# A change to a kernel

A Trainium2 kernel in Tile. Each change is traced through the code before it is run; then its result is given, and at the end why.

## The inputs

From the reference program:

~~~python
D_MODEL = 1024
BATCH = 1
SEQ = 1024
DEPTH = 2
GRID_W = 64
CTX_LEN = 256
MIX_WIDTH = D_MODEL
GROUP_WIDTH = MIX_WIDTH // 4
Q_BLOCK = 128
ROPE_BASE = 10000.0
EPS = 1e-6
MLA_HEADS = 4
MLA_NOPE = 64
MLA_ROPE = 32
MLA_V = GROUP_WIDTH // MLA_HEADS
MLA_Q_RANK = 192
MLA_KV_RANK = 128
GQA_HEADS = 4
GQA_KV_HEADS = 2
GQA_HEAD_DIM = GROUP_WIDTH // GQA_HEADS
SSM_GROUP = 16
SSM_GROUPS = GROUP_WIDTH // SSM_GROUP
SSM_STATE = 64
HY_WIDTH = GROUP_WIDTH
HY_ORDER = 2
HY_EMB = 33
HY_BANDS = (HY_EMB - 1) // 2
HY_HIDDEN = 64
HY_CONV = 3
HY_FAST_DECAY = 0.3
HY_SLOW_DECAY = 1.5
HY_DECAY_TARGET = 1e-2
MLA_COLS = MLA_Q_RANK + MLA_KV_RANK + MLA_ROPE + GROUP_WIDTH
GQA_COLS = (GQA_HEADS + 2 * GQA_KV_HEADS) * GQA_HEAD_DIM + GROUP_WIDTH
SSM_COLS = 2 * GROUP_WIDTH
HY_COLS = (HY_ORDER + 1) * HY_WIDTH + GROUP_WIDTH
IN_COLS = MLA_COLS + GQA_COLS + SSM_COLS + HY_COLS
kernel_name = 'hybrid_parallel_group_dit_block'
~~~

The reference program's inputs, by name, type and shape:

~~~text
x: float32 [1, 1024, 1024]
c: float32 [1, 1024]
ctx: float32 [1, 256, 1024]
c_ctx: float32 [1024]
w_mod: float32 [2, 1024, 3072]
b_mod: float32 [2, 3072]
g_pre: float32 [2, 1024]
g_post: float32 [2, 1024]
w_in: float32 [2, 1024, 2912]
w_out: float32 [2, 1024, 1024]
mla_g_cq: float32 [2, 192]
mla_w_uq: float32 [2, 192, 384]
mla_g_ckv: float32 [2, 128]
mla_w_ukv: float32 [2, 128, 512]
gqa_g_q: float32 [2, 64]
gqa_g_k: float32 [2, 64]
ssm_lambda_re: float32 [2, 2, 16, 64]
ssm_lambda_im: float32 [2, 2, 16, 64]
ssm_log_step: float32 [2, 2, 16]
ssm_b_re: float32 [2, 2, 16, 64, 16]
ssm_b_im: float32 [2, 2, 16, 64, 16]
ssm_c_re: float32 [2, 2, 16, 16, 64]
ssm_c_im: float32 [2, 2, 16, 16, 64]
ssm_d: float32 [2, 256]
ssm_glu_w: float32 [2, 256, 256]
ssm_glu_b: float32 [2, 256]
hy_conv_w: float32 [2, 3, 768]
hy_conv_b: float32 [2, 768]
hy_f_w1: float32 [2, 33, 64]
hy_f_b1: float32 [2, 64]
hy_f_freq1: float32 [2, 64]
hy_f_w2: float32 [2, 64, 64]
hy_f_b2: float32 [2, 64]
hy_f_freq2: float32 [2, 64]
hy_f_w3: float32 [2, 64, 1024]
hy_bias: float32 [2, 2, 256]
~~~

## The kernel

This version passes the check below. Parts that the changes do not touch are left out, as marked.

~~~python
import math
from contextlib import ExitStack
from functools import partial
import numpy as np
import concourse.bass as bass
import concourse.tile as tile
from concourse import mybir
from concourse._compat import with_exitstack
F32 = mybir.dt.float32
F32R = mybir.dt.float32r
I32 = mybir.dt.int32
AF = mybir.ActivationFunctionType
# ... lines 13 to 88 left out
def _layout(I):
# ... lines 90 to 115 left out
    L["w_qkv"] = blocks([cs[i * 128:(i + 1) * 128] for i in range(7)])
# ... lines 117 to 150 left out
class K:
    def __init__(self, tc, A, out):
        self.tc, self.nc, self.A, self.out = tc, tc.nc, A, out
# ... lines 154 to 157 left out
    def load(self, out, in_):
        out, in_ = (x.bitcast(F32) if x.dtype == F32R else x for x in (out, in_))
        return self.nc.sync.dma_start(out=out, in_=in_)
# ... lines 161 to 196 left out
    def setup(self, es):
# ... lines 198 to 201 left out
        self.dram = es.enter_context(tc.tile_pool(name="dram", bufs=1, space=DRAM))
# ... lines 203 to 226 left out
    def mod_block(self, l, P, blk):
        ps = self.f("mps")
        for k in range(8):
            hi, lo = self.wload(self.A["w_mod"][l, blk, :, k], [128, 512], *((self.wp, 2) if k % MA == MA - 1 else (P, MB)), (self.nc.vector, self.nc.gpsimd, self.nc.vector)[k % MC])
# ... lines 231 to 251 left out
    def mod_steps(self, P, feed, l, blk):
# ... lines 253 to 270 left out
    def mod_cols(self, l, P):
# ... lines 272 to 277 left out
        def put(blk, ms):
# ... lines 279 to 281 left out
            k = blk % 2 * 4
            dst = (shf if blk < 2 else scl)[:, k:k + 4, :]
            self.tt(dst, pt, bt[:, blk * 4:blk * 4 + 4].unsqueeze(2).to_broadcast([128, 4, 2]), ADD)
            if blk >= 2:
                self.stt(dst, dst, 1.0, gp[:, k:k + 4].unsqueeze(2).to_broadcast([128, 4, 2]), ADD, MUL)
        return scl, shf, put
    def modulation(self, l, P):
        scl, shf, put = self.mod_cols(l, P)
        for blk in range(4):
            put(blk, self.mod_block(l, P, blk))
        return scl, shf
    def mod_gates(self, l, steps):
        gD = self.mg = self.dram.tile([4, 1024], F32, name=f"modg{l}")
        for blk in range(2):
            for ms in steps(l, 4 + blk):
                if ms is not None:
                    self.later.append(partial(self.store, gD[:, blk * 512:(blk + 1) * 512], ms))
                yield
    def mod_next(self, l, steps, P):
        *self.mod, put = self.mod_cols(l, P)
        for blk in range(4):
            for ms in steps(l, blk):
                if ms is not None:
                    self.later.append(partial(put, blk, ms))
                yield
    def gate_rows(self, l, n, P, R):
        A = self.A
        self.gt = []
        for which in range(n):
            g = P.tile([128, 1024], F32, name=f"gt{which}")
            self.load(g, A["g_post"][l].partition_broadcast(128))
            self.gt.append(g)
            for h in (slice(0, 512), slice(512, 1024)):
                mg = R.tile([5, 512], F32, tag="owr", name="mg", bufs=4)
                self.load(mg[0:4, :], self.mg[:, h])
                self.load(mg[4:5, :], A["b_modg"][l][:, h])
                def put(which=which, g=g, h=h, mg=mg):
                    ps = self.f("gps")
                    self.mm(ps, self.sel[:, which:which + 1].to_broadcast([5, 128]), mg)
                    self.tt(g[:, h], ps, g[:, h], MUL)
                self.later.append(put)
                yield
    def load_x(self, dst, i):
        A = self.A
        if i < 8:
            self.load(dst, A["x"].rearrange("(c t) d -> t c d", t=8)[i])
        else:
            v = A["ctx"].rearrange("(c t) d -> t c d", t=8)
            for q in range(4):
                self.load(dst[q * 32:(q + 1) * 32, :], v[4 * (i - 8) + q])
    def xn_tile(self, P, xt, xn, junk):
        ss = P.tile([128, 1], F32, tag="ss", name="ss", bufs=3)
        self.act(junk, xt, AF.Square, accum_out=ss)
        rs = P.tile([128, 1], F32, tag="rs", name="rs", bufs=3)
        self.rsqrt(rs, ss, 1, 1.0 / 1024)
        self.ts(xn, xt, rs)
    def norm_cols(self, P, tiles, xns, scl, shf, hh, hl, hb=2):
        w = 0 if tiles[0] < 8 else 1
        n = 128 * len(tiles)
        c0 = tiles[0] * 128
        for k in range(0, 8, 2):
            ps = self.b1("xps").rearrange("p (k n) -> p k n", k=2)
            h = P.tile([128, 2, n], F32, tag="h32", name="h32", bufs=hb)
            for j in range(2):
                for q, xn in enumerate(xns):
                    self.tr(ps[:, j, q * 128:(q + 1) * 128], xn[:, (k + j) * 128:(k + j + 1) * 128])
            for j in range(2):
                a, b = scl[:, k + j, w:w + 1], shf[:, k + j, w:w + 1]
                if k % 4:
                    self.ts(h[:, j], ps[:, j], a, b)
                else:
                    self.act(h[:, j], ps[:, j], AF.Identity, scale=a, bias=b)
            hi = hh[:, k:k + 2, c0:c0 + n]
            self.nc.vector.tensor_copy(hi, h)
            self.lo(hl[:, k:k + 2, c0:c0 + n], h, hi, self.nc.gpsimd)
    def wload(self, src, shape, P, bufs, eng):
        raw = P.tile(shape, F32, tag="wraw", name="wraw", bufs=bufs)
        hi, lo = (self.wp.tile(shape, F32R, tag="w" + t, name="w" + t, bufs=4) for t in ("hi", "lo"))
        self.load(raw, src)
        self.nc.scalar.copy(hi, raw)
        self.lo(lo, raw, hi, eng)
        return hi, lo
    def wblock(self, src):
        w = [self.wload(src[:, h * 4:h * 4 + 4, :], [128, 4, 128], self.wp, 2, self.nc.gpsimd) for h in range(2)]
        return tuple(lambda k, i=i: w[k // 4][i][:, k % 4, :] for i in (0, 1))
    def inproj_cols(self, src, n, sink, step=512):
        hi, lo = self.wblock(src)
        c0 = 0
        while c0 < n:
            m = min(step if c0 else 512, n - c0)
            ps = self.f("ipc")
            c = slice(c0, c0 + m)
            for k in range(8):
                self.mm3(ps[:, :m], (hi(k), lo(k)), (self.hh[:, k, c], self.hl[:, k, c]), k == 0, k == 7)
            sink(ps, c0, m)
            c0 += m
    def inproj_raw(self, src, n, dst, P):
        def sink(ps, c0, m):
            o = P.tile([128, 512], F32, tag="ipo", name="ipo", bufs=3)
            self.nc.scalar.copy(o[:, :m], ps[:, :m])
# ... lines 382 to 389 stand in the diff
            self.store(self.qkvD[:, blk, c0:c0 + m], o[:, :m])
            if blk not in self.SUMS:
                return
            r, s, k, d = self.SUMS[blk]
            sq = P.tile([128, 512], F32, tag="ipo", name="sq", bufs=3)
            self.act(sq[:r, :m], ps[:r, :m], AF.Square)
            late.extend((sq, t) for t in range(m // 128))
            if m == 512:
                return
            nt = len(late)
            q = ps[:, 384:384 + nt * k].rearrange("p (t k) -> p t k", k=k)
            for i, (sq, t) in enumerate(late):
                self.mm(q[:, i], sq[:r, t * 128:t * 128 + 128], self.bsel[:r, s:s + k], i == 0, i == nt - 1)
            late.clear()
            i1 = (c0 + m) // 128
            dst = self.rs[:, i1 - nt:i1, d:d + k]
            if blk == 6:
# ... lines 407 to 413 stand in the diff
            self.act(th[:, :m], ps[:, :m], AF.Tanh, scale=0.5)
            self.stt(th[:, :m], th[:, :m], 1.0, ps[:, :m], ADD, MUL)
            self.store(self.gD[:, g, c0:c0 + m], th[:, :m])
        self.inproj_cols(self.A["w_col"][l, 8 + g], n, sink)
    def sin_layer(self, P, pss, fr, fb, n, h):
        a = P.tile([128, n], F32, tag="fdec", name="fa")
        for c, ps in pss:
            self.act(a[:, c], ps, AF.Identity, scale=fr, bias=fb)
        q = P.tile([128, n], F32, tag="hfilt", name="fq", bufs=2)
        self.ts(q, a, 1.0 / (2 * math.pi), MAGIC, MUL, ADD)
        self.ts(q, q, -MAGIC, None, ADD)
        c1 = 6.28125
        c2 = 0.0019350051879882812
        c3 = 2 * math.pi - c1 - c2
        for c in (c1, c2, c3):
            self.stt(a, q, -c, a, MUL, ADD)
        pi = 3.1415925
        self.ts(a, a, pi, -pi, ALU.min, ALU.max)
        self.act(h, a, AF.Sin)
        return h
    def half_dft8(self, P, A, B, dst, sub):
        W = 128
        tt, stt = self.tt, self.stt
        g = P.tile([128, 2, W], F32, tag="hg", name="hg")
        s = P.tile([128, 4, W], F32, tag="hs", name="hs")
        O = P.tile([128, 3, W], F32, tag="ho", name="ho")
        tt(g, A[:, 0:2], A[:, 2:4], ADD)
        tt(s[:, 1:4:2], A[:, 0:2], A[:, 2:4], SUB)
        tt(dst[:, 0, :], g[:, 0, :], g[:, 1, :], ADD)
        tt(dst[:, 4, :], g[:, 0, :], g[:, 1, :], SUB)
        stt(s[:, 0, :], s[:, 3, :], R2, B[:, 0, :], MUL, ADD)
        stt(s[:, 2, :], s[:, 3, :], -R2, B[:, 0, :], MUL, ADD)
        tt(O[:, 1, :], B[:, 1, :], B[:, 3, :], SUB)
        f = g[:, 0]
        tt(f, B[:, 1, :], B[:, 3, :], ADD)
        stt(O[:, 0, :], f, R2, B[:, 2, :], MUL, ADD)
        stt(O[:, 2, :], f, R2, B[:, 2, :], MUL, SUB)
        a, b = (SUB, ADD) if sub else (ADD, SUB)
        tt(dst[:, 1:4, :], s[:, 0:3], O, a)
        tt(dst[:, 7:4:-1, :], s[:, 0:3], O, b)
    def filters(self, l, P, ctx):
        nc, A = self.nc, self.A
        nz = 640 if ctx else 512
        zz = P.tile([66, nz], F32, tag="hfilt", name="zz", bufs=2)
        self.load(zz, A["z"][:, :nz])
        w1 = P.tile([66, 128], F32, name="fw1")
        w2 = P.tile([128, 128], F32, name="fw2")
        w3 = P.tile([128, 1024], F32, name="fw3")
        nc.vector.memset(w1, 0.0)
        nc.vector.memset(w2, 0.0)
        par = P.tile([128, 4], F32, name="fpar")
        self.load(par, A["f_par"][l])
        for th in range(2):
            q = slice(th * 64, th * 64 + 64)
            self.load(w1[th * 33:th * 33 + 33, q], A["f_w1"][l])
            self.load(w2[q, q], A["f_w2"][l])
        fb = P.tile([128, 2], F32, name="fb")
        self.tt(fb, par[:, 0:2], par[:, 2:4], MUL)
        raw = P.tile([128, 1024], F32, tag="hfilt", name="fw3r", bufs=2)
        for th in range(2):
            self.load(raw[th * 64:th * 64 + 64, :], A["f_w3"][l])
        w3v, raw = (x.rearrange("p (o d x c) -> p o d x c", o=2, d=2, x=2) for x in (w3, raw))
        for d, op in enumerate((ADD, SUB)):
            self.tt(w3v[:, :, d], raw[:, :, 0], raw[:, :, 1], op)
        bias = P.tile([128, 4], F32, name="hbias")
        self.load(bias, A["hy_bias"][l].rearrange("p o h -> p (o h)"))
        ff = P.tile([128, 2, 8, 128], F32, tag="fdft", name="fff")
        self.load(ff, A["dftf"])
        nf = P.tile([128, 2, 4, 128], F32, name="fnf")
        self.ts(nf, ff[:, :, 4:8], -1.0)
        h = zz
        for i, w in enumerate((w1, w2)):
            pss = []
            for c in (slice(0, 512), slice(512, nz))[:1 + ctx]:
                ps = self.a("fps")[:, :c.stop - c.start]
                self.mm(ps, w, h[:, c])
                pss.append((c, ps))
            h = P.tile([128, nz], F32, tag=("kt", "fh")[i], name="fh")
            self.sin_layer(P, pss, par[:, 2 + i:3 + i], fb[:, i:i + 1], nz, h)
            yield
        out = []
        for kind in range(1 + ctx):
# ... lines 496 to 503 left out
            def build(hf, o):
# ... lines 505 to 509 left out
                for q in range(0, nt, 2):
                    for ks in ((0,), (1,)) if kind else ((0, 1),):
                        ps = self.a("hps").rearrange("p (k d c) -> p k d c", k=2, d=2)[:, :len(ks)]
                        for x, k in enumerate(ks):
                            th, c0 = (k, 512) if kind else divmod((q + k) * 128, 512)
                            r = slice(th * 64, th * 64 + 64)
                            self.mm(ps[:, x], h[r, c0:c0 + 128], w3v[r, o, :, hf, :])
                        e = slice(q + ks[0], q + ks[-1] + 1)
# ... lines 518 to 538 left out
                p0, d0 = pp[0:1, 0, :], dd[0:1, 0, :]
                self.tt(d0, p0, d0, ADD)
# ... lines 541 to 543 left out
                self.tt(p0, d0, br[0:1, :128], ADD)
# ... lines 545 to 627 left out
    def short_conv(self, out, x, cw, cb, n):
        self.act(out, x, AF.Identity, scale=cw[:, 1:2], bias=cb)
        for tap, o, y in ((0, (slice(1, 8), slice(0, n)), (slice(0, 7), slice(0, n))),
                          (0, (slice(0, 1), slice(1, n)), (slice(7, 8), slice(0, n - 1))),
                          (2, (slice(0, 7), slice(0, n)), (slice(1, 8), slice(0, n))),
                          (2, (slice(7, 8), slice(0, n - 1)), (slice(0, 1), slice(1, n)))):
# ... lines 634 to 646 left out
    def long_conv(self, P, src, kd, last, sink):
# ... lines 648 to 665 left out
        gens = [spectrum(slice(i, i + self.HW)) for i in range(0, 128, self.HW)]
# ... lines 667 to 671 left out
        for h in range(2):
# ... lines 673 to 681 left out
            sink(h, po)
            yield
        yield
    def hyena(self, l, P, hyD, kD, sc):
# ... lines 686 to 691 left out
        for hf in range(2):
# ... lines 693 to 709 left out
            def gate(x):
                def sink(h, po):
                    t = slice(h * 4, h * 4 + 4)
                    self.tt(x[:, t], po, x[:, t], MUL)
                return sink
# ... lines 715 to 777 left out
        nc, A = self.nc, self.A
# ... lines 779 to 945 left out
    def ssm_tables(self, l, P, poles):
        nc, A = self.nc, self.A
# ... lines 948 to 955 left out
        for d in range(2):
            r = slice(d * 64, d * 64 + 64)
# ... lines 958 to 964 left out
        for gc in range(4):
            gs = slice(gc * G, gc * G + G)
# ... lines 967 to 1015 left out
        for x, tag in enumerate(("sE", "sF")):
            gx = slice(x * 8, x * 8 + 8)
# ... lines 1018 to 1025 left out
    def ssm(self, l, P, uD, yD, tabs, ctx):
# ... lines 1027 to 1034 left out
        def readout(gc):
            gs = slice(gc * G, gc * G + G)
# ... lines 1037 to 1043 left out
        for x in range(2):
            gx = slice(x * 8, x * 8 + 8)
            src = uD[:, x].rearrange("(g h) n -> h g n", h=16)
            for t in range(8):
                r = slice(t * 16, t * 16 + 16)
                self.load(U[r, gx, 32:160], src[:, :, t * 128:t * 128 + 128])
                self.load(U[r, gx, 0:32], src[:, :, 1024 + t * 32:1056 + t * 32])
        def drive(gc):
            gs = slice(gc * G, gc * G + G)
# ... lines 1053 to 1068 left out
        def scan(gc, tb, D, rt):
# ... lines 1070 to 1082 left out
            f, b = slice(0, 64), slice(64, 128)
# ... lines 1084 to 1092 left out
        def read(gc, V, Fm, mt):
            gs = slice(gc * G, gc * G + G)
# ... lines 1095 to 1101 left out
            if gc % 4 == 3:
                x = gc // 4
                gx = slice(x * 8, x * 8 + 8)
                dst = yD[:, x].rearrange("(g h) n -> h g n", h=16)
                for t in range(8):
                    r = slice(t * 16, t * 16 + 16)
# ... lines 1108 to 1121 left out
    def ssm_finish(self, l, P, uD, yD, ctx):
        nc, A = self.nc, self.A
# ... lines 1124 to 1129 left out
        dd = P.tile([128, 2], F32, name="sdd")
        self.load(dd, A["ssm_d"][l])
        for c0 in range(0, N, 256):
            n = min(256, N - c0)
            c = slice(c0, c0 + n)
            z = P.tile([128, 2, 256], F32, tag="sz", name="sz")[:, :, :n]
            for hf in range(2):
                y = P.tile([128, 256], F32, tag="sgy", name="sgy", bufs=2)[:, :n]
                g = P.tile([128, 256], F32, tag="sgg", name="sgg", bufs=2)[:, :n]
                self.load(y, yD[:, hf, c])
                self.load(g, uD[:, hf, c])
                self.stt(y, g, dd[:, hf:hf + 1], y, MUL, ADD)
                self.act(g, y, AF.Square)
                self.ts(g, g, 0.044715, 1.0, MUL, ADD)
                self.tt(g, g, y, MUL)
                self.act(g, g, AF.Tanh, scale=0.7978845608028654)
                self.stt(z[:, hf], g, 1.0, y, ADD, MUL)
                yield
            for hf in range(2):
                cs = slice(hf * 128, hf * 128 + 128)
                ps = self.b1("sglu")[:, :n]
                for k in range(2):
                    self.mm(ps, gw[:, k, cs], z[:, k], k == 0, k == 1)
                th = P.tile([128, 256], F32, tag="sth", name="sth", bufs=2)[:, :n]
                self.act(th, ps, AF.Tanh, scale=0.25, bias=gb[:, hf:hf + 1])
                self.stt(th, th, 1.0, z[:, hf], ADD, MUL)
                self.store(self.mixD[:, 4 + hf, c], th)
                yield
    CHUNKS = ((0, 256), (256, 256), (512, 256), (768, 256), (1024, 256))
    def split(self, P, ps, tag, bufs=3):
        r, n = ps.shape
        t = P.tile([128, 2, 256], F32R, tag=tag, name="sp", bufs=bufs)[:r, :, :n]
        self.nc.scalar.copy(t[:, 0], ps)
        self.lo(t[:, 1], ps, t[:, 0])
        return t
    def put_v(self, P, dst, i, v, nh):
        m = 4 // nh
        t = P.tile([128, 4, 128], F32R, tag="pv", name="pv", bufs=2).rearrange("p (m h) d -> p m h d", m=m)
        self.nc.scalar.copy(t[:, :, :, 0:64], v)
        self.lo(t[:, :, :, 64:128], v, t[:, :, :, 0:64])
        for a in range(m):
            self.store(dst[:, i + a, :, 0:128], t[:, a])
            self.store(dst[:, i + a, :, 128:192], t[:, a, :, 0:64])
    def split_w(self, W, src, shape, name):
        hi = W.tile(shape, F32R, name=name + "h")
        lo = W.tile(shape, F32R, name=name + "l")
        raw = W.tile([128, shape[1]], F32, tag="pv", name="swr", bufs=2)
        self.load(raw, src)
        self.nc.scalar.copy(hi, raw)
        self.lo(lo, raw, hi, self.nc.gpsimd)
        return hi, lo
    def prep(self, l, W, nq):
        nc, A = self.nc, self.A
        def dram(nm, shape):
            return self.dram.tile(shape, F32, name=f"{nm}{l}")
        self.gP, self.gV = dram("gP", [3, 128, 2, 1280]), dram("gV", [128, 10, 2, 192])
        self.mQ, self.mK = dram("mQ", [2, 128, 2, 1280]), dram("mK", [2, 128, 2, 1280])
        self.mS, self.mR = dram("mS", [128, 2, 1280]), dram("mR", [32, 2, 1280])
        self.mV = dram("mV", [128, 10, 4, 192])
        self.nrs = self.cp.tile([128, 10, 8], F32, tag="nrs", name="nrs")
        def const(nm, shape, src):
            t = W.tile(shape, F32, name=nm)
            self.load(t, src)
            return t
        eps = const("eps", [128, 8], A["eps"].partition_broadcast(128))
        g = const("gqk", [128, 2, 2], A["gqk"][l])
        gq, gk = const("mgq", [128, 2], A["g_cq"][l]), const("mgk", [128, 1], A["g_ckv"][l])
        uq = self.split_w(W, A["w_uq"][l, :128], [128, 512], "uq0")
        raw = W.tile([128, 512], F32, tag="pv", name="swr", bufs=2)
        self.load(raw, A["w_uq"][l, 128:])
        u1 = W.tile([128, 512], F32R, name="uq1")
        nc.scalar.copy(u1, raw)
        self.lo(u1[64:128], raw[64:128], u1[64:128], nc.gpsimd)
        uk = self.split_w(W, A["w_ukv"][l], [128, 512], "ukv")
        self.tt(self.rs, self.rs, eps.unsqueeze(1).to_broadcast([128, 10, 8]), ADD)
        self.tt(self.rs, self.rs, self.nhalf[:, 0:8].unsqueeze(1).to_broadcast([128, 10, 8]), ALU.pow, nc.gpsimd)
        self.ts(self.nrs, self.rs, -1.0)
        for c0, n in self.CHUNKS:
            c = slice(c0, c0 + n)
            i0, nt = c0 // 128, n // 128
# ... lines 1210 to 1216 stand in the diff
            kr = W.tile([32, 2, 256], F32, tag="pkr", name="pkr")
            self.load(kr, self.qkvD[64:128, 6, c].rearrange("(s i) n -> i s n", s=2))
            if lat:
                y = W.tile([128, 3, 256], F32, tag="py", name="py")
                for s in range(4):
                    self.load(y[s * 32:s * 32 + 32, p0:], self.qkvD[(s ^ 1) * 32:(s ^ 1) * 32 + 32, p0:3, c])
                rg = W.tile([128, 2, 256], F32, tag="prg", name="prg")
                self.load(rg, A["rope"][:, 0:2, c])
                rp = W.tile([128, 2, 256], F32, tag="prg", name="prp")
                self.load(rp, A["rope"][:, 2:4, c])
            def temp():
                return W.tile([128, 256], F32, tag="pR", name="pR", bufs=2)
            def rotate(p):
                gi = p // 2
                R = temp()
                if not lat:
                    self.act(R, x[:, p], scale=g[:, 0, gi:gi + 1])
                    return R
                self.stt(R, x[:, p], g[:, 0, gi:gi + 1], rg[:, 0], MUL, MUL)
                self.stt(y[:, p], y[:, p], g[:, 1, gi:gi + 1], rg[:, 1], MUL, MUL)
                self.tt(R, R, y[:, p], ADD, nc.gpsimd)
                return R
            rT = W.tile([8, 256], F32, tag="prT", name="prT")[:, :n]
            ps = self.b("prt")[:8, :n]
            for j in range(nt):
                self.tr(ps[:, j * 128:j * 128 + 128], self.rs[:, i0 + j])
            nc.scalar.copy(rT, ps)
            bc = self.b("pbc").rearrange("p (i n) -> p i n", i=2)
            for h in range(2):
                self.mm(bc[h * 64:h * 64 + 64, 0], self.ident[:8, 4 + h:5 + h].to_broadcast([8, 64]), rT, True, False)
            self.mm(bc[:, 1], self.ident[:8, 7:8].to_broadcast([8, 128]), rT, False, True)
            self.stt(x[:, 5], x[:, 5], gk, bc[:, 1], MUL, MUL)
            t = self.split(W, x[:, 5], "mck", 1)
            CK = (t[:, 0], t[:, 1])
            CQ = []
            if need_q:
                for a in range(2):
                    v = x[:, 4 + 2 * a]
                    self.act(v, v, scale=gq[:, a:a + 1])
                    t = self.split(W, v, f"mcq{a}", 1)
                    CQ.append((t[:, 0], t[:, 1]))
            def up(ps, s):
                self.mm3(ps, (uq[0][:, s], uq[1][:, s]), CQ[0], True, False)
                self.mm(ps, u1[:, s], CQ[1][0], False, False)
                self.mm(ps, u1[:64, s], CQ[1][1][:64], False, True)
            R = rotate(2)
            self.tt(R, R, bc[:, 0], MUL)
            self.store(self.gP[2, :, :, c], self.split(W, R, "psp"))
            for p in range(2 if need_q else 0):
                self.store(self.gP[p, :, :, c], self.split(W, rotate(p), "psp"))
            for i in range(0, nt, 2):
                ps = self.b1("gv")[:, :256].rearrange("p (i c) -> p i c", i=2)
                for j in range(2):
                    self.tr(ps[:, j], x[:, 3, (i + j) * 128:(i + j + 1) * 128])
                self.put_v(W, self.gV, i0 + i, ps.rearrange("p i (h d) -> p i h d", h=2), 2)
            for i in range(nt):
                ps = self.b1("mv")[:, :256]
                t = slice(i * 128, i * 128 + 128)
                self.mm3(ps, (CK[0][:, t], CK[1][:, t]), (uk[0][:, 256:512], uk[1][:, 256:512]), True, True)
                self.put_v(W, self.mV, i0 + i, ps.rearrange("p (i h d) -> p i h d", i=1, h=4), 4)
            k0, k1 = kr[:, 0], kr[:, 1]
            if lat:
                self.tt(kr, kr, rp[:32], MUL, nc.gpsimd)
                self.tt(k0, k0, k1, ADD, nc.gpsimd)
            self.store(self.mR[:, :, c], self.split(W, k0, "psp"))
            for p in range(2):
                s = slice(p * 128, p * 128 + 128)
                ps = self.b("mkn")[:, :n]
                self.mm3(ps, (uk[0][:, s], uk[1][:, s]), CK, True, True)
                self.store(self.mK[p, :, :, c], self.split(W, ps, "psp"))
                if need_q:
                    ps = self.b1("mqn")[:, :n]
                    up(ps, s)
                    self.store(self.mQ[p, :, :, c], self.split(W, ps, "psp"))
            if need_q:
                pr = []
                for s in range(2 if lat else 1):
                    ps = (self.b, self.b1)[s]("mqr")[:, :n]
                    up(ps, slice(256 + s * 128, 384 + s * 128))
                    pr.append(ps)
# ... lines 1297 to 1305 left out
    def attention(self, l, pools, nq, side):
        nc = self.nc
        W, L, P = pools
# ... lines 1309 to 1351 left out
        def load_q(x):
# ... lines 1353 to 1356 left out
            if h == 0:
                c = slice(x["q"] * 256, x["q"] * 256 + 256)
# ... lines 1359 to 1399 left out
        def exp(qi, x):
# ... lines 1401 to 1403 left out
            b, rs = m[:, 4 + qi:5 + qi], scale(self.rs, x, qi)
            if x["lat"]:
                self.act(pt[:, 0:1024], x["S"][qi], AF.Exp, bias=b, scale=rs, accum_out=m[:, 6 + qi:7 + qi])
            self.act(pt[:, 1024:1280], x["cx"][:, qi, :], AF.Exp, bias=b, scale=rs, accum_out=m[:, 8 + qi:9 + qi])
# ... lines 1408 to 1443 left out
        def rows(x):
            return (slice(0, 64), slice(64, 128)) if x["h"] == 0 else (slice(64, 128), slice(0, 64))
# ... lines 1446 to 1492 left out
    def out_weights(self, l, P, R):
        wh = P.tile([128, 8, 1024], F32R, name="owh")
        wl = P.tile([128, 8, 1024], F32R, name="owl")
        halves = [(k, slice(h, h + 512)) for k in range(8) for h in (0, 512)]
# ... lines 1497 to 1503 left out
    def outproj(self, l, P, i, w, gt, getx, putx):
        nc = self.nc
        wh, wl = w
        c = slice(i * 128, i * 128 + 128)
# ... lines 1508 to 1519 left out
        for k in range(8):
            st, sp = k == 0, k == 7
            for a, b, s, p in ((mh, wh, st, False), (mh, wl, False, False), (ml, wh, False, sp)):
                for h in range(2):
                    hs = slice(h * 512, h * 512 + 512)
                    self.mm(ps[:, hs], a[:, k, :], b[:, k, hs], s, p)
        xt = P.tile([128, 1024], F32, tag="oxt", name="oxt")
        getx(xt, i)
        y = P.tile([128, 1024], F32, tag="oy", name="oy", bufs=4)
        ss = P.tile([128, 1], F32, tag="oss", name="oss", bufs=2)
        self.act(y, ps, AF.Square, accum_out=ss)
        rs = P.tile([128, 1], F32, tag="ors", name="ors", bufs=2)
        self.rsqrt(rs, ss, 1, 1.0 / 1024)
        self.stt(y, ps, rs, gt, MUL, MUL)
        self.tt(y, y, xt, ADD, nc.gpsimd)
        putx(y, i)
        return y, ps
def weave(*gens):
    out = [None] * len(gens)
    live = dict(enumerate(gens))
    while live:
        for i, g in list(live.items()):
            try:
                next(g)
            except StopIteration as e:
                out[i] = e.value
                del live[i]
    return out
LANES = "spfh", "hspf"
SCRIPT = "FTuuqhhhqqqqqqhhh", "Whhuuhqqqqqqqhhh"
@with_exitstack
def dit_kernel(ctx: ExitStack, tc: tile.TileContext, A, out):
    k = K(tc, A, out)
    k.setup(ctx)
    nc = tc.nc
    xD = k.dram.tile([128, 10, 1024], F32, name="xD")
    ot = out.rearrange("(c t) d -> t c d", t=8)
    hp = None
    for l in range(2):
        need = l == 0
        n = 1280 if need else 1024
        k.mixD = k.dram.tile([128, 8, 1280], F32, name=f"mixD{l}")
        k.gD = k.dram.tile([128, 8, 1280], F32, name=f"gD{l}")
        k.qkvD = k.dram.tile([128, 7, 1280], F32, name=f"qkvD{l}")
        uD = k.dram.tile([128, 2, 1280], F32, name=f"uD{l}")
        yD = k.dram.tile([128, 2, 1280], F32, name=f"yD{l}")
        hyD = k.dram.tile([128, 6, 1280], F32, name=f"hyD{l}")
        if l == 0:
            hp = ExitStack()
            H = hp.enter_context(k.pool("hp"))
            k.hh = H.tile([128, 8, 1280], F32R, name="hh")
            k.hl = H.tile([128, 8, 1280], F32R, name="hl")
        ws = ExitStack()
        k.wp = ws.enter_context(k.pool("wp", side="right"))
        px = ExitStack()
        k.psx = px.enter_context(tc.tile_pool(name="psx", bufs=1, space=PSUM))
        with k.pool("fil", side="right") as F, k.pool("pol") as Q:
            fil = k.filters(l, F, need)
            next(fil)
            mr = ExitStack()
            if l == 0:
                M = mr.enter_context(k.pool("mod"))
                with tc.high_priority(20000):
                    k.mod_setup(M)
                    scl, shf = k.modulation(0, M)
            with k.pool("polt") as P, tc.high_priority(20000):
                poles = k.ssm_poles(l, P, Q)
            if l == 0:
                with tc.high_priority(20000), k.pool("np") as P:
                    for g0 in range(0, 10, 2):
                        xns = []
                        for i in (g0, g0 + 1):
                            xt = P.tile([128, 1024], F32, tag="xt", name="xt", bufs=2)
                            k.load_x(xt, i)
                            xn = P.tile([128, 1024], F32, tag="xn", name="xn", bufs=3)
                            k.xn_tile(P, xt, xn, xn)
                            xns.append(xn)
                        k.norm_cols(P, (g0, g0 + 1), xns, scl, shf, k.hh, k.hl, 3)
            mr.close()
            tr = ExitStack()
# ... lines 1600 to 1605 stand in the diff
                try:
                    next(gens[c])
                except StopIteration as e:
                    done[c] = e.value
                    tr.close() if c == "t" else None
                return True
            def scan():
                with k.pool("ssm") as Q:
                    weave(k.ssm(l, Q, uD, yD, done["t"], need))
            blocks = dict.fromkeys("uqh", 0)
            for c in SCRIPT[l]:
                if c in blocks:
                    x = blocks[c]
                    blocks[c] += 1
# ... lines 1620 to 1626 stand in the diff
                    step(c)
                elif c in "FT":
                    while step(c.lower()):
                        pass
                elif c == "W":
                    while step("f") | step("t"):
                        pass
            kf = done["f"]
        with tc.high_priority(20000):
            hr = ExitStack()
            for c in LANES[l]:
                if c == "h":
                    weave(k.hyena(l, hr.enter_context(k.pool("hyp", side="right")), hyD, *kf[:2]))
                elif c == "s":
                    scan()
                elif c == "p":
                    with k.pool("pre") as Q:
                        k.prep(l, Q, n)
                else:
                    with k.pool("ssf") as R:
                        weave(k.ssm_finish(l, R, uD, yD, need))
                        if need:
                            with k.pool("hyc") as Q:
                                weave(k.hyena_ctx(l, Q, hyD, *kf[2:]))
            hr.close()
        for g in range(8):
            k.inproj_gate(l, g, n, k.wp)
        px.close()
        ws.close()
        hp.close()
        wo = ExitStack()
        k.ps2 = wo.enter_context(tc.tile_pool(name="ps2", bufs=2, space=PSUM))
        def side(R):
            with k.pool("ma", side="right") as M:
                gates, cols = [(l, 4), (l, 5)], [(1, b) for b in range(4)] if l == 0 else []
                steps = partial(k.mod_steps, M, k.mod_feed(M, gates + cols))
                yield from k.mod_gates(l, steps)
                if cols:
                    yield from k.mod_next(1, steps, M)
            O = wo.enter_context(k.pool("wo", side="right"))
            yield from k.out_weights(l, O, R)
            yield from k.gate_rows(l, 2 if need else 1, O, R)
        with k.pool("att") as W, k.pool("asl") as L, k.pool("ast") as P:
            k.attention(l, (W, L, P), n, side(W))
        w = k.wo
        if l == 0:
            hp = ExitStack()
            H = hp.enter_context(k.pool("hp"))
            k.hh = H.tile([128, 8, 1280], F32R, name="hh")
            k.hl = H.tile([128, 8, 1280], F32R, name="hl")
        with k.pool("op") as P:
            def getx(t, i):
                if l == 0:
                    k.load_x(t, i)
                else:
                    k.load(t, xD[:, i])
            def putx(t, i):
                k.store(xD[:, i] if l == 0 else ot[i], t)
            tiles = range(10 if need else 8)
            xns = []
            for i in tiles:
                y, ps = k.outproj(l, P, i, w, k.gt[i // 8], getx, putx)
                if i == tiles[-1]:
                    wo.close()
                if l == 0:
                    k.xn_tile(P, y, y, ps)
                    xns.append(y)
                    if len(xns) == 2:
                        k.norm_cols(P, (i - 1, i), xns, *k.mod, k.hh, k.hl)
                        xns = []
_OUTS = [((1, 1024, 1024), "float32")]
def kernel(**inputs):
    import concourse.bacc as _bacc
    from concourse.bass_utils import run_bass_kernel_spmd as _run
    nc = _bacc.Bacc("TRN2", target_bir_lowering=False, num_devices=1)
    arrays = {**_consts(), **_layout({n: np.asarray(a) for n, a in inputs.items()})}
    feeds, A = {}, {}
    for name, a in arrays.items():
        a = np.ascontiguousarray(a)
        feeds[f"in_{name}_dram"] = a
        A[name] = nc.dram_tensor(f"in_{name}_dram", a.shape, mybir.dt.from_np(a.dtype), kind="ExternalInput").ap()
# ... lines 1708 to 1713 left out
~~~

## The check

Each version is built for the chip and then run in the instruction-level simulator with its race detector on. The run must end, and the outputs must be finite and agree with the reference within bounds. A version can fail by a data race, a semaphore race, a deadlock, NaN or inf, wrong values, a read of memory that it has not written, or a refusal by the build. The simulator fills memory that was never written with NaN and refuses most reads of bytes that still belong to an earlier tile. Tile gives a tile its slot at its first write; tiles of one tag take their slots in the order in which the code first writes them, while other ready work may be reordered; a deadlock over slots is found when the kernel is built.

## Change 1, to the kernel above

~~~diff
--- before.py
+++ after.py
@@ -382,8 +382,9 @@
             self.store(dst[:, c0:c0 + m], o[:, :m])
         self.inproj_cols(src, n, sink)
     SUMS = {0: (128, 0, 2, 0), 1: (128, 0, 2, 2), 2: (128, 2, 2, 4), 4: (128, 4, 1, 6), 6: (64, 4, 1, 6), 5: (128, 5, 1, 7)}
-    def inproj_qkv(self, l, blk, P):
+    def inproj_qkv(self, l, blk, n, P):
         late = []
+        n = n if blk in (0, 1, 4) else 1280
         def sink(ps, c0, m):
             o = P.tile([128, 512], F32, tag="ipo", name="ipo", bufs=3)
             self.nc.scalar.copy(o[:, :m], ps[:, :m])
@@ -407,7 +408,7 @@
                 self.tt(dst, q, dst, ADD)
             else:
                 self.nc.vector.tensor_copy(dst, q)
-        self.inproj_cols(self.A["w_qkv"][l, blk], 1280, sink, 384 if blk in self.SUMS else 512)
+        self.inproj_cols(self.A["w_qkv"][l, blk], n, sink, (384 if n == 1280 else 256) if blk in self.SUMS else 512)
     def inproj_gate(self, l, g, n, P):
         def sink(ps, c0, m):
             th = P.tile([128, 512], F32, tag="ipo", name="ipt", bufs=3)
@@ -1210,7 +1211,8 @@
             lat, need_q = c0 < 1024, c0 < nq
             p0 = 0 if need_q else 2
             x = W.tile([128, 7, 256], F32, tag="px", name="px")
-            self.load(x[:, p0:6], self.qkvD[:, p0:6, c])
+            for p in (slice(0, 6),) if need_q else (slice(2, 4), slice(5, 6)):
+                self.load(x[:, p], self.qkvD[:, p, c])
             if need_q:
                 for h in range(2):
                     self.load(x[h * 64:h * 64 + 64, 6], self.qkvD[0:64, 6, c])
@@ -1600,6 +1602,8 @@
             gens = {"f": fil, "t": k.ssm_tables(l, tr.enter_context(k.pool("tab")), poles)}
             done = {}
             k.rs = k.cp.tile([128, 10, 8], F32, tag="rs", name="rs")
+            if not need:
+                nc.vector.memset(k.rs, 1.0)
             def step(c):
                 if c in done:
                     return False
@@ -1620,7 +1624,7 @@
                 if c == "u":
                     k.inproj_raw(A["w_col"][l, x], 1280, uD[:, x], k.wp)
                 elif c == "q":
-                    k.inproj_qkv(l, x, k.wp)
+                    k.inproj_qkv(l, x, n, k.wp)
                 elif c == "h":
                     k.inproj_raw(A["w_col"][l, 2 + x], n, hyD[:, x], k.wp)
                 elif c in "ft":
~~~

### Trace

1. Hunks in order.
   - `inproj_qkv` gains `n` and then sets `n = n if blk in (0, 1, 4) else 1280`.
   - The `inproj_cols` call takes that `n`, with step 384, 256 or 512. It touches the `ipc` PSUM tile, `ipo` tiles, `qkvD` and `rs`.
   - `prep` splits the load of `x`, so chunks without queries load slots 2, 3 and 5 only.
   - In layer 1, `nc.vector.memset(k.rs, 1.0)` follows the `rs` tile call (cp pool, tag `rs`).
   - The caller passes `n`.

2. Call and names. `k.inproj_qkv(l, x, n, k.wp)` matches `(self, l, blk, n, P)`. In `dit_kernel`, `n = 1280 if need else 1024` is set at the top of each pass, and no printed line rebinds it before the call. For layer 0 every block keeps 1280 with steps 384 or 512, so only layer 1 blocks 0, 1 and 4 change.

3. Trips for block 0, layer 1, from `m = min(step if c0 else 512, n - c0)`: (0, 512), (512, 256), (768, 256). Trip one adds 4 entries to `late` and returns. Trip two adds 2, so nt = 6. The sums go to columns 384 to 395, clear of data columns 0:256. `i1 = (512 + 256) // 128 = 6`, so dst is `rs[:, 0:6, 0:2]`. Trip three: nt = 2, i1 = 8, dst `rs[:, 6:8, 0:2]`. The last trip has m = 256, so nothing is left in `late`. Would step 384 have served? It would give 512, 384, 128, which also flushes; 256 merely evens the chunks.

4. Does the first sum matmul (`i == 0` as start) damage the bank? By the Trainium skill's PSUM page, `first_mm` clears written-bits of the whole bank, not data. The projection group is already stopped at k == 7, and later sums hit other columns with clear bits, so they overwrite. The readers of `ps[:, :m]` (`scalar.copy`, Square) share the bank with these writes; Tile serializes accesses of two engines to one bank. `sq` tiles: at most two live before a flush (trips one and two), and tag `ipo` has 3 slots. An `o` tile comes between them: o1, sq1, o2, sq2. sq2 takes o1's slot, which frees after its store. This matches the 1280 sequence, whose trips also hold two `sq`.

5. What of `rs[:, 8:10]` in layer 1? Columns 0:4 and 6 are no longer written there by blocks 0, 1 and 4. Block 6 keeps 1280: flushes at 0:7 and 7:10, with `self.tt(dst, q, dst, ADD)` reading column 6 of tiles 8 and 9. Those bytes hold 1.0 from the memset. SCRIPT[1] has seven q steps taken in increasing block order, so block 4 precedes 6, and tiles 0:8 of column 6 come from block 4. Its copies replace the 1.0, so no added offset remains in tiles 0:8.

6. Later reads of the filled values: `prep` adds eps and raises all of `rs` to a power; 1.0, or 1.0 plus a sum of squares, gives a finite result. `self.tr(ps[:, ...], self.rs[:, i0 + j])` takes all 8 columns, and one-hot `ident` columns 4, 5 and 7 select the key sums. The dummy columns are multiplied by zero and are finite. Key columns 4, 5 and 7 come from blocks 2 and 5 at full 1280.

7. Could the memset deadlock over the `rs` slot? The printed code omits the cp depth. With one slot it waits for layer 0's `rs` readers, in `prep` and attention, all written earlier. None depends on a layer 1 write. The order of first writes in tag `rs` stays layer 0, then layer 1. The tile is FP32 in SBUF on VectorE, which is legal.

8. `prep`, layer 1, last chunk c0 = 1024: `need_q` and `lat` are false. Loaded: slots 2, 3 and 5. Read: `rotate(2)` uses `x[:, 2]` and returns before `y`; the transposes use `x[:, 3]`; CK uses `x[:, 5]`. Slots 4 and 6 are read under `if need_q`, slots 0 and 1 under `range(2 if need_q else 0)`. `kr` reads block 6, rows 64:128, at full 1280. For c0 = 0 and 768, `slice(0, 6)` reads columns below 1024, all written. The `y` load is under `lat`, so it too stays below 1024.

9. Do other readers of `qkvD` blocks 0, 1 or 4 past 1024 exist? None is printed. Attention's left-out lines cannot be checked; its visible scale takes `self.rs` per query tile, and queries stop at nq = 1024.

10. Weighing: no fault found. The riskiest new access is block 6's add over tiles 8 and 9 of column 6, closed by `nc.vector.memset(k.rs, 1.0)`; the unloaded slot 4 is closed by `if need_q`. The forecast is a pass.

Verdict before the run: it passes the check (chance of passing: 94 in 100).

### Result

The version passed the check. It also gave the right result on a Trainium2 chip.

## Why change 1 passed

A near version produced NaN or inf:

~~~text
NonfiniteError: qkvD1_11729 has 32768 nan elements, 25%
~~~

From that version to this one:

~~~diff
--- before.py
+++ after.py
@@ -1212,5 +1212,6 @@
             p0 = 0 if need_q else 2
             x = W.tile([128, 7, 256], F32, tag="px", name="px")
-            self.load(x[:, p0:6], self.qkvD[:, p0:6, c])
+            for p in (slice(0, 6),) if need_q else (slice(2, 4), slice(5, 6)):
+                self.load(x[:, p], self.qkvD[:, p, c])
             if need_q:
                 for h in range(2):
~~~

In layer 1, `n = n if blk in (0, 1, 4) else 1280` leaves columns 1024:1280 of `qkvD` blocks 0, 1 and 4 unwritten. The place most easily broken is the last `prep` chunk, c0 = 1024, where `need_q` is false and p0 is 2.

The near version kept `self.load(x[:, p0:6], self.qkvD[:, p0:6, c])`. That reads four blocks, 2 to 5, over 128 partitions and 256 columns: 131072 elements. Block 4 alone makes 128 × 256 = 32768 of them, a quarter, which is the message's `32768 nan elements, 25%` in `qkvD1_11729`. The simulator's NaN fill then reached a checked load, although slot 4 is used only under `if need_q`. The new tuple `(slice(2, 4), slice(5, 6))` skips block 4.

The kernel before the change was protected because `inproj_qkv` passed 1280 for every block. The rule, from the check and the message, is that a load must not take in bytes that nothing wrote, even if no later line uses them.

`rs` has the same gap in tiles 8 and 9. `nc.vector.memset(k.rs, 1.0)` closes it before block 6 adds into column 6 and before `prep` transposes all eight columns. A version without that memset was not run.

The trace in hindsight. Step 8 decided it: it listed slots 2, 3 and 5 as loaded in the last chunk and matched each to a read, with slots 4 and 6 read only under `if need_q`. Steps 5 and 6 closed the `rs` gap. Recounted: trips 512, 256, 256; sums in columns 384 to 395; block 6 flushes 0:7 and 7:10. Step 7 rested on the unprinted depth of the cp pool, and step 9 on left-out attention lines; the pass settles that the build finds no slot deadlock and that no checked read meets the unwritten columns. The chip run also gave the right result.

To carry over. When a producer is cut to fewer columns for some blocks, check every load that slices across blocks, including parts it fetches but never uses, and every statistics tile whose rows those blocks used to fill.
